# A change to a kernel

A Trainium2 kernel in raw Bass. Each change is traced through the code before it is run; then its result is given, and at the end why.

## The inputs

From the reference program:

~~~python
D_MODEL = 1024
BATCH = 1
SEQ = 256
DEPTH = 2
DH = 64
QBLK = 128
NSA_HEADS = 8
NSA_GROUPS = 2
NSA_R = NSA_HEADS // NSA_GROUPS
L_CMP = 32
D_CMP = 16
CMP_HIDDEN = 128
L_SLC = 64
N_SEL = 8
WINDOW = 512
MLA_HEADS = 4
MLA_NOPE = 64
MLA_ROPE = 32
MLA_V = 64
MLA_Q_LORA = 384
MLA_KV_LORA = 128
ROPE_THETA = 10000.0
FOX_HEADS = 4
XA_HEADS = 4
MEM_LEN = 256
D_FF = 4 * D_MODEL
T5_BUCKETS = 32
T5_MAX_DIST = 128
NSA_W = NSA_HEADS * DH
NSA_KV = NSA_GROUPS * DH
MLA_W = MLA_HEADS * MLA_V
FOX_W = FOX_HEADS * DH
XA_W = XA_HEADS * DH
IN_SIZES = (NSA_W, NSA_KV, NSA_KV, NSA_KV, NSA_KV, NSA_KV, NSA_KV, 3 * NSA_HEADS,
            MLA_Q_LORA, MLA_KV_LORA, MLA_ROPE,
            FOX_W, FOX_W, FOX_W, FOX_HEADS)
N_IN = sum(IN_SIZES)
DN_ALPHA = (2 * DEPTH) ** 0.25
DN_BETA = (8 * DEPTH) ** -0.25
LN_EPS = 1e-5
RMS_EPS = 1e-6
NEG = -1e30
FORCE = 1e4
BRANCH_W = D_MODEL // 2
N_BRANCHES = 3
POOL_WINDOWS = (2, 4, 8, 16)
POOL_GROUPS = 4
RET_HEADS = 4
RET_CHUNK = 128
def setup_inputs(seed=0):
    out = dict(first_inputs(seed))
    for name, value in second_inputs(seed + 1).items():
        if name != "x":
            out[name + "_2"] = value
    return out
def setup_inputs(seed=0):
    import zlib
    import numpy as np
    out = dict(_drawn_inputs(seed))
    spreads = {}
    factors = {'cmp_pe': 6.588,
     'mla_q_norm': 8.0,
     'mla_kv_norm': 8.0,
     'b_ada_2': 4.66,
     'pool_scale_2': 3.999,
     'ret_norm_g_2': 6.827,
     'rwkv_w2_2': 7.319,
     'rwkv_a0_2': 7.826,
     'rwkv_k_k_2': 3.738,
     'rwkv_k_a_2': 3.877,
     'rwkv_ln_w_2': 7.105,
     'rwkv_ln_b_2': 43.423}
    for name, (base, spread) in spreads.items():
        noise = np.random.default_rng([zlib.crc32(name.encode()), seed]).standard_normal(out[name].shape)
        drawn = base * np.exp(spread * noise) if base else spread * noise
        out[name] = __import__('jax').numpy.asarray(drawn.astype(out[name].dtype))
    for name, factor in factors.items():
        out[name] = (out[name] * factor).astype(out[name].dtype)
    return out
~~~

## The kernel

This version passes the check below. Parts that the changes do not touch are left out, as marked.

~~~python
import collections
from contextlib import ExitStack
import numpy as np
import concourse.bass as bass
from concourse import mybir
F32 = mybir.dt.float32
I32 = mybir.dt.int32
F32R = mybir.dt.float32r
ALU = mybir.AluOpType
ACT = mybir.ActivationFunctionType
AX = mybir.AxisListType.X
L = 2
# ... lines 13 to 18 left out
    table, at = {}, 0
# ... lines 20 to 34 left out
def piece_keys():
    keys = []
    for l in range(L):
# ... lines 38 to 57 left out
SECOND = """rw6 rw0 rw1 rw2 rw3 rw4 rw5 rq0 rq1 rk0 rk1 u0 u1 rv0 rv1 rg0 rg1 pg0 pg1
         wg0 wg1 h0_0 h0_1 h0_2 h0_3 h1_0 h1_1 h1_2 h1_3 h2_0 h2_1 h2_2 h2_3 bw0_0 bw0_1 bw1_0 bw1_1
         bw2_0 bw2_1 out0 out1 out2 out3"""
LATER = FIRST.replace("misc fq", "fq misc")
PLAN = [(l, key, NARROW.get(key, PW)) for parts in ((FIRST, LATER), (SECOND, SECOND)) for l in range(L)
# ... lines 63 to 88 left out
    def now(self):
        return self.sem, self.n
# ... lines 91 to 101 left out
        self.e, self.met = e, {}
    def wait_ge(self, sem, n):
        if self.met.get(id(sem), 0) < n:
            self.met[id(sem)] = n
            self.e.wait_ge(sem, n)
# ... lines 107 to 154 left out
class Mem:
    def __init__(self, nc, ctx):
# ... lines 157 to 171 left out
        self.x3 = v(x, t=2, c=1024)
        self.small = sb(ctx, "small", 160)
        self.adac = sb(ctx, "adac", 48)
        self.v2 = sb(ctx, "v2", L * V2N)
# ... lines 176 to 178 left out
        self.cst = v(sb(ctx, "cst", 36 * L), l=L, c=36)
        s1 = ExitStack()
        S = lambda n, c: sb(s1, n, c)
# ... lines 182 to 188 left out
        self.v1 = S("v1", L * V1N)
# ... lines 190 to 222 left out
        self.hs = hs = S("hs", 384)
        self.hk4 = v(hs[:, 0:64], g=2, n=32)
        self.hv4 = v(hs[:, 64:320], g=2, j=4, n=32)
# ... lines 226 to 244 left out
        S = lambda n, c: sb(s2, n, c)
# ... lines 246 to 257 left out
        self.bt = v(S("bt_", 1024), c=4, n=256)
        self.kt = v(S("kt_", 1024), c=4, n=256)
# ... lines 260 to 265 left out
        self.sc2 = S("sc2", 160)
# ... lines 267 to 274 left out
        self.fgr = self.AR.rearrange("p c n a k -> p (c n a k)")[:, 0:1024]
        self.A2 = [None] * L
        zs = [None] * L
        for l in range(L):
# ... lines 279 to 363 left out
class Engines:
    def __init__(self, nc, ctx, A, out):
# ... lines 366 to 369 left out
        self.scr = nc.dram_tensor("scr", (8, 512), F32, kind="Internal").ap()
        self.sems = {n: sem(n + "_done") for n in ("tensor", "vector", "scalar", "gpsimd")}
        arrivals = ["xT0", "xT1", "fq half", "cg", "c", "v2", "pos", "freq", "c1", "v1", "oh", "x", "memT", "late", "fg", "rows",
                    "c2", "v2b", "scr", "toep", "out0", "out1", "uq", "w1k", "w1v", "xk", "xv"] + [f"piece{i}" for i in range(RAW)] \
            + [f"ada{i}" for i in range(ADA_SLOTS)]
        self.sems |= {n: sem(n + "_here") for n in arrivals}
        self.at = collections.defaultdict(lambda: (None, 0))
# ... lines 377 to 388 left out
def tensor_program(w, K):
    e, M, P, ps, at, done = w.e, K.mem, K.tensor, K.psum, K.at, K.done
# ... lines 391 to 399 left out
    def weights(l, key):
        return K.part(PIECE[l, key])
# ... lines 402 to 448 left out
    def wide(l, name, key, j, xT, x_at, first=True, last=True, tiles=(0, 1)):
        kh, ch = j // 2, j % 2
        hl = [v(h, k=4, c=512) for h in weights(l, key)]
        for i in tiles:
            t = ps.take(w, name, i, ch, l, keep=True) if first and kh == 0 else ps[name, i, ch, l]
# ... lines 454 to 458 left out
            if last and kh == 1:
                m.then_inc(*P(name, i, ch, l))
                ps.give(name, i, ch, l)
# ... lines 462 to 488 left out
    def queries(l, u, j):
        kind, i, p = u
        h = pair_heads(u)[j]
        tok = slice(i * 128, (i + 1) * 128)
        if kind[0] == "n":
            r = slice(64 * (h // 4), 64 * (h // 4) + 64)
# ... lines 495 to 497 left out
        r = slice(64 * (h % 2), 64 * (h % 2) + 64)
# ... lines 499 to 520 left out
        nt, S = key_tiles(u), M.Sr[slot(l, u)]
# ... lines 522 to 564 left out
    def job1(l, name):
# ... lines 566 to 625 left out
        elif name == "kc":
# ... lines 627 to 629 left out
            w.wait_ge(*at["hs", 0, l])
# ... lines 631 to 635 left out
            w.wait_ge(*at["hs", 1, l])
            for g in range(2):
                last = mm(t[:, g * 256:(g + 1) * 256], M.hs[:, 64 + 128 * g:192 + 128 * g],
                          w2v.unsqueeze(1).to_broadcast([128, 4, 64]), True, True)
            last.then_inc(*P("vc", l))
    def cmp_scores(l, i):
# ... lines 642 to 646 left out
        for j in range(4):
            for g in range(2):
                r = slice(64 * g, 64 * g + 64)
# ... lines 650 to 741 left out
    def cross(l):
# ... lines 743 to 768 left out
        for ch in range(2):
            cross_out(l, 1, ch)
# ... lines 771 to 792 left out
    def cross_out(l, i, ch):
        hl = [v(h, k=2, c=1024) for h in weights(l, "xo")]
        w.wait_ge(*at["xOT", i, l])
        t = ps.take(w, "xo", i, ch, l)
        for k in range(2):
            low_half(l, "xo", k, 2)
            last = mm3(t[:, :], [h[:, k, i * 128:(i + 1) * 128] for h in M.A1],
                       [h[:, k, ch * 512:(ch + 1) * 512] for h in hl], k == 0, k == 1)
        last.then_inc(*P("xo", i, ch, l))
    def mlp(l):
# ... lines 803 to 808 left out
        if l < L - 1:
# ... lines 810 to 814 left out
    for l in range(L):
# ... lines 816 to 819 left out
    def heads_of(h):
        return slice(64 * h, 64 * h + 64)
    def half(r):
        return slice(64 * r, 64 * r + 64)
# ... lines 824 to 843 left out
    def prepare(l, jobs):
# ... lines 845 to 854 left out
        for j in (6, 0, 1, 2, 3, 4, 5):
            nch = 2 if j < 6 else 1
            gemmT(l, ("rw", j), f"rw{j}", X, ("X", "h", l), widths=(128,) * nch, ncol=128 * nch)
            if j == 4:
                t = ps.take(w, "ksum", l)
                w.wait_ge(*at["kk2", l])
                for c in range(4):
                    last = mm(t[0:8, 0:256], M.hsel[:, c, :], M.kt[:, c, :], c == 0, c == 3)
# ... lines 863 to 891 left out
        turn_heads(l, (("bN",), ("kN",)), [t[:, :, 0:128] for t in (M.bt, M.kt)])
# ... lines 893 to 933 left out
        for i in range(2):
            t = ps.take(w, "ret", i, l)
            for h in range(4):
                w.wait_ge(*at["ST", h, l])
                o, c = t[:, h * 128:(h + 1) * 128], slice(h * 128, (h + 1) * 128)
# ... lines 939 to 1005 left out
    def chunk(l, i, jobs):
        Z = M.Z[l]
        key_scores(l, i, "GB", M.bt, (0, 1))
        key_scores(l, i, "GB", M.bt, (2, 3))
        ts = halves("LM", i, l)
        for r, q, k in crossed(4):
            h, c, tok = half(r), 2 * q + k // 2, slice(64 * (k % 2), 64 * (k % 2) + 64)
            last = mm(ts[q][h, 64 * k:64 * k + 64], M.AR[h, c, i, 0, tok], M.bt[h, c, i * 128:(i + 1) * 128][:, tok], True, True)
        made(last, "LM", i, l)
        jobs.fill()
        for lv in range(1, 6):
# ... lines 1017 to 1036 left out
            if lv == 4:
                key_scores(l, i, "GK", M.kt, (0, 1))
                key_scores(l, i, "GK", M.kt, (2, 3))
# ... lines 1040 to 1091 left out
    for l in range(L):
# ... lines 1093 to 1107 left out
def vector_program(w, K):
    e, M, V, ps, at, done = w.e, K.mem, K.vector, K.psum, K.at, K.done
    X, x3, xh3, small, ui = M.X, M.x3, M.xh3, M.small, M.ui
# ... lines 1111 to 1113 left out
    def split_to(n, half=1):
        while state["split"] <= min(2 * n + half, 2 * len(PLAN) - 1):
            m, h = divmod(state["split"], 2)
            state["split"] += 1
            if not low_on_pool(m):
                raw, (hi, lo), c = K.raw(m), K.part(m), PLAN[m][2] // 2
# ... lines 1120 to 1127 left out
    def bank(*name):
        w.wait_ge(*done[name if len(name) > 1 else name[0]])
        return ps[name]
# ... lines 1131 to 1135 left out
    def residual(l, name, i, ch):
        o, t = x3[:, i, ch * 512:(ch + 1) * 512], bank(name, i, ch, l)
        e.scalar_tensor_tensor(out=o, in0=o, scalar=ALPHA, in1=t[:, :], op0=ALU.mult, op1=ALU.add).then_inc(*V())
        ps.free((name, i, ch, l), V.now())
        w.wait_ge(*V.now())
        stats(i, ch)
    def stats(i, ch):
        q = 64 + 24 * i + 6 * ch
        e.bn_stats(small[:, q:q + 6], x3[:, i, ch * 512:(ch + 1) * 512]).then_inc(*V())
# ... lines 1145 to 1150 left out
    def normalize(l, n, i):
# ... lines 1152 to 1155 left out
        if i:
# ... lines 1157 to 1161 left out
            e.tensor_scalar(xh3[:, 1, 0:512], x3[:, 1, 0:512], s[:, 26:27], s[:, 31:32], ALU.subtract,
                            ALU.mult).then_inc(*V("xh", 1, 0, name, l))
    def add_and_norm(l, name, n, following):
        for i in range(2):
            for ch in range(2):
                residual(l, name, i, ch)
                if i and ch == 0:
# ... lines 1169 to 1211 left out
    def column(table, u):
        p = u[2]
        c = slice(p, p + 5, 4) if u[0][0] == "n" else slice(2 * p, 2 * p + 2)
# ... lines 1215 to 1223 left out
    def soften(l, u):
# ... lines 1225 to 1233 left out
        S = M.Sr[slot(l, u)][:, :, 0:nk]
        scale = float(96 ** -0.5) if u[0] == "m" else 0.125
        e.scalar_tensor_tensor(out=S, in0=b, scalar=scale, in1=mask_of(u), op0=ALU.mult, op1=ALU.add).then_inc(*V())
# ... lines 1237 to 1239 left out
        e.tensor_reduce(column(M.nmv, u), S, AX, ALU.max, negate=True).then_inc(*V("max", u, l))
# ... lines 1241 to 1308 left out
    def cmp_hidden(l, s_):
        t = bank(f"h{s_}", l)
        ga, gb, bias = M.hs[:, 320:350], M.hs[:, 352:382], M.hs[:, 350:351]
# ... lines 1312 to 1323 left out
    def cmp_active(l, s_):
        ga, gb = M.hs[:, 320:350], M.hs[:, 352:382]
# ... lines 1326 to 1328 left out
        if s_ == 0:
            e.tensor_tensor(M.hk4[:, :, 0:15], v(gb, g=2, n=15), v(ga, g=2, n=15), ALU.mult).then_inc(*V("hs", 0, l))
        else:
            for g in range(2):
                e.tensor_tensor(M.hv4[:, g, :, 0:15], gb[:, 15 * g:15 * g + 15].unsqueeze(1).to_broadcast([128, 4, 15]),
                                ga[:, 15 * g:15 * g + 15].unsqueeze(1).to_broadcast([128, 4, 15]),
                                ALU.mult).then_inc(*V("hs", 1, l))
# ... lines 1336 to 1441 left out
        e.tensor_tensor(v(M.xtmp, h=8, d=64), v(t[:, :], h=8, d=64), ri.unsqueeze(2).to_broadcast([128, 8, 64]),
                        ALU.mult).then_inc(*V())
# ... lines 1444 to 1467 left out
    def mixer(l):
# ... lines 1469 to 1490 left out
        for bq in (2, 1, 0):
            for j in range(4):
# ... lines 1493 to 1499 left out
                else:
                    tmp = M.Pr[k % 2]
                    k += 1
                    e.scalar_tensor_tensor(out=tmp, in0=g, scalar=1.0, in1=t[:, :], op0=ALU.add, op1=ALU.mult).then_inc(*V())
                    ps.free((("br", bq, j), l), V.now())
                    w.wait_ge(*V.now())
                    e.tensor_tensor(m, m, tmp, ALU.add).then_inc(*V("merged", bq, j, l))
# ... lines 1507 to 1527 left out
    def cross(l):
# ... lines 1529 to 1544 left out
        for ch in range(2):
            residual(l, "xo", 0, ch)
# ... lines 1547 to 1556 left out
    def angles():
        small_, cs, tmp = small, M.cs, M.Pr[0]
# ... lines 1559 to 1562 left out
        ang, rr = v(tmp[:, 0:128], t=2, d=64), v(tmp[:, 128:256], t=2, d=64)
# ... lines 1564 to 1609 left out
    def mlp(l):
# ... lines 1611 to 1632 left out
        if l < L - 1:
# ... lines 1634 to 1636 left out
        for ch in range(2):
            residual(l, "dn", 0, ch)
# ... lines 1639 to 1646 left out
    def last_norm(l, i):
# ... lines 1648 to 1650 left out
        for h in range(2):
            c = slice(512 * h, 512 * h + 512)
            e.scalar_tensor_tensor(out=x3[:, i, c], in0=x3[:, i, c], scalar=small[:, 24 + 2 * i:25 + 2 * i], in1=M.rows[:, c],
# ... lines 1654 to 1656 left out
        for h in range(2):
            c = slice(512 * h, 512 * h + 512)
            w.wait_ge(*begun[h])
            e.scalar_tensor_tensor(out=x3[:, i, c], in0=x3[:, i, c], scalar=small[:, 30 + i:31 + i],
                                   in1=M.rows[:, 1024 + 512 * h:1536 + 512 * h], op0=ALU.mult, op1=ALU.add).then_inc(
                *V("x done", i, h, 0))
    def sum_squares(b, i):
        w.wait_ge(*at["squares", i, b])
        q = small[:, 36 + 2 * i:38 + 2 * i]
        e.scalar_tensor_tensor(out=M.sc2[:, 2 + i:3 + i], in0=q[:, 0:1], scalar=1e-6, in1=q[:, 1:2], op0=ALU.add,
                               op1=ALU.add).then_inc(*V("rvar", i, b))
    def scale_rows(b, i):
        w.wait_ge(*at["rrstd", i, b])
        e.tensor_scalar(M.Z[b].xs[:, i, 0:512], x3[:, i, 0:512], M.sc2[:, 4 + i:5 + i], None, ALU.mult).then_inc(
# ... lines 1671 to 1678 left out
    def low_of(b, i, q):
        n_ = slice(i * 128, (i + 1) * 128)
# ... lines 1681 to 1698 left out
    for l in range(L):
# ... lines 1700 to 1703 left out
    sc2 = M.sc2
# ... lines 1705 to 1746 left out
    def headnorm(banks, name, n, d, eps, dsts):
        nh = n * len(banks)
        st, mv = sc2[:, 48:48 + 6 * nh], sc2[:, 100:100 + 2 * nh]
        mv2 = mv.rearrange("p (h a) -> p h a", a=2)
        va, rv = sc2[:, 120:120 + nh], sc2[:, 130:130 + nh]
# ... lines 1752 to 1772 left out
    def prepare(l, jobs):
# ... lines 1774 to 1783 left out
        for j in (6, 0, 1, 2, 3, 4, 5):
# ... lines 1785 to 1797 left out
            if j in (2, 3):
                w.wait_ge(*V.now())
                for c in (2 * j - 4, 2 * j - 3):
                    e.tensor_scalar(M.bt[:, c, :], M.k4[:, c, :], second_vectors(l, "kk")[:, c:c + 1], None, ALU.mult).then_inc(
# ... lines 1802 to 1806 left out
        for cp in range(2):
            t = bank("kn", cp, l)
            o = M.bt[:, 2 * cp:2 * cp + 2, :]
# ... lines 1810 to 1814 left out
        lw, cu, aa, r4, k4, v4, ee, bt, kt = M.lw, M.cu, M.aa, M.r4, M.k4, M.v4, Z.ee, M.bt, M.kt
# ... lines 1816 to 1818 left out
        e.tensor_tensor(kt, bt, aa, ALU.mult).then_inc(*V("bt a", l))
        for c in range(4):
            for i in range(2):
                n_ = slice(i * 128, (i + 1) * 128)
# ... lines 1823 to 1826 left out
        sS, mid = sc2[:, 36:40], sc2[:, 40:48]
# ... lines 1828 to 1846 left out
        e.scalar_tensor_tensor(out=ar_a, in0=spl(lw), scalar=-1.0, in1=spl(bt), op0=ALU.mult, op1=ALU.mult).then_inc(*V("ar a", l))
        w.wait_ge(*at["e-", l])
        w.wait_ge(*V.now())
        e.tensor_tensor(bt, kt, ee, ALU.mult).then_inc(*V("b", l))
        w.wait_ge(*at["kd", l])
        w.wait_ge(*V.now())
        e.tensor_tensor(kt, k4, ee, ALU.mult).then_inc(*V("k", l))
# ... lines 1854 to 1916 left out
    def turn_y(l, i):
        n_ = slice(i * 128, (i + 1) * 128)
        w.wait_ge(*at["scaled", l])
        for q in range(2):
            t = bank("wT", q, i, l)
            e.tensor_tensor(M.bt[:, 2 * q:2 * q + 2, n_], v(t[:, 0:256], c=2, n=128), M.sgW[:, 2 * q:2 * q + 2, n_],
# ... lines 1923 to 1925 left out
        e.tensor_tensor(M.sgW[:, :, n_], M.bt[:, :, n_], M.bon[:, :, n_], ALU.add).then_inc(*V("oW", i, l))
    def rwkv_low(l, i):
        n_ = slice(i * 128, (i + 1) * 128)
# ... lines 1929 to 1935 left out
    def chunk(l, i, jobs):
# ... lines 1937 to 1943 left out
        else:
            w.wait_ge(*done["chunk", 0, l])
            w.wait_ge(*V.now())
        key_scores(l, i, "GB", Z.GB)
        for q in range(2):
            keep_where(lev(M.sl), Z.LM[:, 4 * q:4 * q + 4, :], part("LM", q, i, l)).then_inc(*V())
            ps.free(("LM", q, i, l), V.now())
        w.wait_ge(*V.now())
        for q in range(2):
            gs = slice(4 * q, 4 * q + 4)
            e.tensor_tensor(Z.MM[:, gs, 0, :], Z.GBd[:, gs, 0:64], lev(M.lev[:, 0, :]), ALU.mult).then_inc(*V())
            e.tensor_tensor(Z.MM[:, gs, 1, :], Z.LM[:, gs, :], lev(M.lev1t), ALU.mult).then_inc(*V("MM", q, 0, i, l))
        jobs.fill()
        for lv in range(1, 6):
            for q in range(2):
                t = part("t1", q, lv, i, l)
                if lv > 1:
                    w.wait_ge(*done["mm", 1, lv - 1, i, l])
                e.tensor_tensor(Z.T1[:, 4 * q:4 * q + 4, :], t, lev(M.lev[:, lv, :]), ALU.mult).then_inc(*V("T1", q, lv, i, l))
                ps.free(("t1", q, lv, i, l), V.now())
            if lv == 5:
                if i == 0:
                    w.wait_ge(*at["GK zero", l])
                key_scores(l, i, "GK", Z.GK)
            jobs.fill()
            for q in range(2):
                t = v(bank("mm", q, lv, i, l)[:, :], g=4, a=2, k=64)
                m = Z.MM[:, 4 * q:4 * q + 4]
                if lv < 5:
                    e.tensor_tensor(m, m, t, ALU.add).then_inc(*V("MM", q, lv, i, l))
                else:
                    e.tensor_tensor(m[:, :, 0, :], m[:, :, 0, :], t[:, :, 0, :], ALU.add).then_inc(*V("MM", q, lv, i, l))
                ps.free(("mm", q, lv, i, l), V.now())
            if (i, lv) == (0, 1):
                gate_affine(l)
            if (i, lv) == (1, 2):
                turn_y(l, 0)
            if (i, lv) == (1, 3):
                rwkv_low(l, 0)
            if lv < 5:
                jobs.fill()
        cols = lambda name, q, *rest: v(bank(name, q, *rest)[:, 0:128], c=2, d=64)
        for q in range(2):
            t = v(bank("W", q, i, l)[:, 0:256], c=2, s=2, d=64)
            e.tensor_copy(Z.Wn[:, 2 * q:2 * q + 2], t).then_inc(*V("Wn", 0, i, l))
            ps.free(("W", q, i, l), V.now())
        jobs.fill()
        solved(l, i, 0)
        jobs.fill()
        for q in range(2):
            o = Z.Wn[:, 2 * q:2 * q + 2, 1, :]
            e.tensor_tensor(o, o, cols("C", q, i, l), ALU.add).then_inc(*V("Wn", 1, i, l))
            ps.free(("C", q, i, l), V.now())
        jobs.fill()
        solved(l, i, 1)
        if i == 0:
            w.wait_ge(*at["sS", l])
            for q in range(2):
                t = bank("S1", q, l)
                e.tensor_tensor(M.S1[:, 2 * q:2 * q + 2, :], v(t[:, 0:128], c=2, d=64),
                                sc2[:, 36 + 2 * q:38 + 2 * q].unsqueeze(2).to_broadcast([128, 2, 64]), ALU.mult).then_inc(*V("S1", l))
                ps.free(("S1", q, l), V.now())
        w.wait_ge(*done["chunk", i, l])
# ... lines 2007 to 2025 stand in the diff
        for i in range(2):
            chunk(l, i, jobs)
        turn_y(l, 1)
        V.mark("v", "end2", l)
        rwkv_low(l, 1)
        V.mark("A2", l, 0)
        V.mark("A2", l, 1)
        jobs.rest()
        for j in range(4):
            merge(l, 2, j)
            if j == 1:
                split_to(PIECE[l, "out1"])
        for j in range(4):
# ... lines 2039 to 2056 stand in the diff
    state = {"split": 0}
    def act(o, a, f, **k):
        return e.activation(o, a, f, **k)
    def copy(o, a):
        return e.activation(o, a, ACT.Copy)
    def split_to(n, half=1):
        while state["split"] <= min(2 * n + half, 2 * len(PLAN) - 1):
            m, h = divmod(state["split"], 2)
            state["split"] += 1
            raw, hi, c = K.raw(m), K.part(m)[0], PLAN[m][2] // 2
            w.wait_ge(*at["fq half" if (m, h) == (PIECE[0, "fq"], 0) else ("piece", m)])
            if m >= SPLIT and h == 0:
                w.wait_ge(*done["piece", m - SPLIT])
            copy(hi[:, h * c:h * c + c], raw[:, h * c:h * c + c]).then_inc(*S("hi", m, h))
    def use(l, key):
        split_to(ahead(PIECE[l, key]))
    def use_half(l, name):
        key, m = name.split(".")
        split_to(PIECE[l, key] + 1 + int(m))
    def bank(*name):
        w.wait_ge(*done[name if len(name) > 1 else name[0]])
        return ps[name]
    def copy_out(l, name, dst, src):
        copy(dst, src).then_inc(*S(name, l))
        ps.free((name, l), S.now())
    def layernorm(l, n):
        name = f"ln{n}"
        if n == 0:
            w.wait_ge(*done["OT", 3, l])
        else:
            w.wait_ge(*done["T", f"ln{n - 1}", l, 3])
            w.wait_ge(*at["x", f"ln{n - 1}", l])
        for i, h in ((0, 0), (0, 1), (1, 1)):
            c = slice(512 * h, 512 * h + 512)
            w.wait_ge(*at["shift", name, i, l])
            act(xh3[:, i, c], x3[:, i, c], ACT.Identity, scale=small[:, 30 + i:31 + i], bias=small[:, i:i + 1]).then_inc(
                *S("xh", i, h, name, l))
    def turned(src, dst, g, b, raws):
        def take(c):
            t = bank(*src, c // 2)
            raw = v(raws[c // 2], c=2, n=256)
            for m in range(2):
                act(raw[:, m, :], t[:, m * 256:(m + 1) * 256], ACT.Identity, scale=g[:, c + m:c + m + 1],
                    bias=b[:, c + m:c + m + 1]).then_inc(*S())
            ps.free((*src, c // 2), S.now())
        def high(c):
            if c % 4:
                w.wait_ge(*S.now())
            else:
                w.wait_ge(*at[("Xraw",) + dst + (c // 2,)])
            copy(X[0][:, c:c + 2, :], v(raws[c // 2], c=2, n=256)).then_inc(*S(*(("Xhi",) + dst + (c // 2,))))
        take(2)
        high(0)
        high(2)
        take(6)
        high(4)
        high(6)
    def norm_turned(l, n):
        lo = V1N * l
        g = M.v1[:, lo + V1O["lng"][0] + 8 * n:lo + V1O["lng"][0] + 8 * n + 8]
        b = M.v1[:, lo + V1O["lnb"][0] + 8 * n:lo + V1O["lnb"][0] + 8 * n + 8]
        w.wait_ge(*at["v1"])
        turned(("T", f"ln{n}", l), ("X", f"ln{n}", l), g, b, M.raws + M.Pr[0:2])
    def turned_weights(l, u):
# ... lines 2121 to 2152 left out
    def small_gates(l):
        az = v(small[:, 48:56], t=2, h=4)
        w.wait_ge(*at["absz", l])
        act(az, az, ACT.Exp, scale=-1.0).then_inc(*S())
# ... lines 2157 to 2160 left out
        act(M.gt, M.misc[:, :, 32:56], ACT.Tanh, scale=0.5).then_inc(*S("tanh gt", l))
    spans = ((0, 384, 384), (384, 512, 128))
    def latent_squares(l):
        w.wait_ge(*at["cq0", l])
        w.wait_ge(*at["cq1", l])
        for i in range(2):
            for m, (a, b, n) in enumerate(spans):
                act(M.xtmp[:, a:b], M.cq[:, i, a:b], ACT.Square, scale=float(n ** -0.5),
                    accum_out=small[:, 32 + 2 * i + m:33 + 2 * i + m]).then_inc(*S("sumsq", l))
                w.wait_ge(*S.now())
    def latent_rows(l):
        w.wait_ge(*at["crstd", l])
        for i in range(2):
            for m, (a, b, n) in enumerate(spans):
                act(M.cq[:, i, a:b], M.cq[:, i, a:b], ACT.Copy, scale=small[:, 36 + 2 * i + m:37 + 2 * i + m]).then_inc(
                    *S("cn", l))
    def job1(l, name):
# ... lines 2178 to 2191 left out
        elif "." in name:
            use_half(l, name)
            if name[0] == "g" and name[5] == "1":
                key, b, j = name[0:4], int(name[1]), int(name[3])
                act(M.gates1[:, b, 2 * j:2 * j + 2, :], v(bank(key, l)[:, :], c=2, n=256), ACT.Tanh, scale=0.5).then_inc(
# ... lines 2197 to 2200 left out
        elif name in ("h0", "h1"):
            gb = M.hs[:, 352:382]
            w.wait_ge(*at["gelu in", int(name[1]), l])
            act(gb, gb, ACT.Tanh, scale=0.7978845608028654).then_inc(*S("gelu tanh", int(name[1]), l))
# ... lines 2205 to 2244 left out
        latent_squares(l)
        attention(l, "n")
        attention(l, "m")
        turn_out(l, 4)
        use(l, "br3")
        use(l, "br2")
        w.wait_ge(*done["g2_3", l])
        merged_high(l, 0)
        use(l, "br0")
        merged_high(l, 1)
        merged_high(l, 2)
        use(l, "br1")
        merged_high(l, 3)
        for j in range(4):
            use(l, f"mix{j}")
    def merged_high(l, j):
        w.wait_ge(*at["merged", 0, j, l])
        copy(X[0][:, 2 * j:2 * j + 2, :], M.mg[:, 2 * j:2 * j + 2, :]).then_inc(*S("mghi", l, j))
    def cross(l):
        split_to(PIECE[l, "xq"])
        layernorm(l, 0)
        norm_turned(l, 0)
        copy_out(l, "xk", M.xk, v(bank("xk", l)[:, :], c=2, n=256))
        use(l, "xq")
        act(M.xq, v(bank("xq", l)[:, :], c=2, n=256), ACT.Copy, scale=0.125).then_inc(*S("xq", l))
        ps.free(("xq", l), S.now())
        split_to(PIECE[l, "up0"])
        u = attention_units("x")
        for k in range(3):
            exponentials(l, u[k])
        turned_weights(l, u[1])
        exponentials(l, u[3])
        turned_cross(l, 0)
        turned_weights(l, u[3])
        turned_cross(l, 1)
        layernorm(l, 1)
        norm_turned(l, 1)
    def turned_cross(l, i):
        copy(M.A1[0][:, 0:2, i * 128:(i + 1) * 128], v(bank("xOT", i, l)[:, 0:256], c=2, n=128)).then_inc(*S("xOThi", i, l))
    def mlp(l):
        for g in range(4):
            for j in range(4 * g, 4 * g + 4):
                use(l, f"up{j}")
                t = bank(("up", j), l)
                hv = v(M.raws[j % 2], c=2, n=256)
                if j >= 2:
                    w.wait_ge(*at["h", l, (j - 2) // 4, (j - 2) % 4])
                act(hv, v(t[:, :], c=2, n=256), ACT.Relu).then_inc(*S("relu", j, l))
                if j == 0:
                    w.wait_ge(*at["c", l])
                    for h in range(2):
                        act(M.Sr[h].rearrange("p j k -> p (j k)"), M.crow[:, 512 * h:512 * h + 512], ACT.Tanh,
                            scale=0.5).then_inc(*S("tanh c", l))
                ps.free((("up", j), l), S.now())
                w.wait_ge(*at["square", j, l])
                copy(M.A1[0][:, 2 * (j % 4):2 * (j % 4) + 2, :], hv).then_inc(*S("hhi", j, l))
            for j in range(4):
                use(l, f"dn{j}_{g}")
                if (l, g, j) == (0, 1, 0):
                    w.wait_ge(*at["angles"])
                    act(M.cs[:, 1], v(M.Pr[0][:, 0:128], t=2, d=64), ACT.Sin).then_inc(*S())
                    w.wait_ge(*at["turned angles"])
                    act(M.cs[:, 0], v(M.Pr[0][:, 128:256], t=2, d=64), ACT.Sin).then_inc(*S("cs"))
        if l < L - 1:
# ... lines 2309 to 2316 stand in the diff
                accum_out=small[:, 36 + 2 * i + h:37 + 2 * i + h]).then_inc(*S("squares", i, b))
    def scale_rows(b, i):
        w.wait_ge(*at["rrstd", i, b])
        act(M.Z[b].xs[:, i, 512:1024], x3[:, i, 512:1024], ACT.Copy, scale=M.sc2[:, 4 + i:5 + i]).then_inc(*S("xs", i, 1, b))
    def modulate(b, i):
        c_ = M.cst[:, b, :]
        w.wait_ge(*at["cst", b])
        t, raw = bank("T", "h", b, i, 1), v(M.Z[b].turn[2 * i + 1], c=4, n=128)
        for c in range(4):
            act(raw[:, c, :], t[:, c * 128:(c + 1) * 128], ACT.Identity, scale=c_[:, 12 + c:13 + c],
                bias=c_[:, 4 + c:5 + c]).then_inc(*S("Xraw", "h", b, i, 1))
        ps.free(("T", "h", b, i, 1), S.now())
    def high_of(b, i, q):
        w.wait_ge(*(at["Xraw", "h", b, i, q]))
        copy(X[0][:, 4 * q:4 * q + 4, i * 128:(i + 1) * 128], v(M.Z[b].turn[2 * i + q], c=4, n=128)).then_inc(
            *S("Xhi", "h", b, i, q))
    def enter(b):
        if b:
            squares(b, 0)
            split_to(PIECE[b, "rw6"])
        else:
            split_to(PIECE[b, "rw6"])
            squares(b, 0)
        scale_rows(b, 0)
        split_to(PIECE[b, "rw0"])
        modulate(b, 0)
        squares(b, 1)
        high_of(b, 0, 0)
        scale_rows(b, 1)
        high_of(b, 0, 1)
        modulate(b, 1)
        for q in range(2):
            high_of(b, 1, q)
    for j in range(4):
        if j == 2:
            split_to(PIECE[0, "fq"], 0)
        w.wait_ge(*at[f"xT{j // 2}"])
        copy(X[0][:, 2 * j:2 * j + 2, :], M.xTr[:, 2 * j:2 * j + 2, :]).then_inc(*S("Xhi", "in", j))
    for l in range(L):
        mixer(l)
        cross(l)
        mlp(l)
    S.mark("s", "first block")
    def begins(what, l):
        w.wait_ge(*done[what, l])
        for q in "vg":
            w.wait_ge(*at[q, what, l])
    def job2(l, name):
        if name[0] == "h":
            use_half(l, name)
            if name[5] == "1":
                b, j, key = int(name[1]), int(name[3]), name[0:4]
                t = bank(key, l)
                begins("ph3", l)
                act(M.gates2[:, b, 2 * j:2 * j + 2, :], v(t[:, :], c=2, n=256), ACT.Tanh, scale=0.5).then_inc(*S("gates2", l))
                ps.free((key, l), S.now())
        elif name == "pr":
            w.wait_ge(*done["X read", l])
            w.wait_ge(*at["oP", l])
            for q in range(2):
                copy(X[0][:, 2 * q:2 * q + 2, :], M.sgP[:, 2 * q:2 * q + 2, :]).then_inc(*S("PRhi", q, l))
            w.wait_ge(*at["oR", l])
            for q in range(2):
                copy(X[0][:, 4 + 2 * q:6 + 2 * q, :], M.sgR[:, 2 * q:2 * q + 2, :]).then_inc(*S("PRhi", 2 + q, l))
        elif name[0:2] == "bw":
            use_half(l, name)
        elif name[0:2] in ("rg", "pg", "wg"):
# ... lines 2384 to 2387 left out
            act(o, v(t[:, :], c=2, n=256), ACT.Tanh, scale=0.5).then_inc(*S("silu", name, l))
# ... lines 2389 to 2393 left out
    def prepare(l, jobs):
# ... lines 2395 to 2400 left out
        for j in (6, 0, 1, 2, 3, 4, 5):
            nch = 2 if j < 6 else 1
            use(l, f"rw{j}")
            if j == 4:
                w.wait_ge(*at["kk", l])
                act(M.kt, M.bt, ACT.Square).then_inc(*S("kk2", l))
# ... lines 2407 to 2418 left out
        for cp in range(2):
            for n, dst, hb in (("lw", M.lw, c_[:, 24:28]), ("aa", M.aa, c_[:, 28:32])):
                t = bank(n, cp, l)
                for m in range(2):
                    c = 2 * cp + m
                    act(dst[:, c, :], t[:, m * 256:(m + 1) * 256], ACT.Tanh, scale=0.5, bias=hb[:, c:c + 1]).then_inc(
# ... lines 2425 to 2429 left out
        sS, ee = M.sc2[:, 36:40], Z.ee
# ... lines 2431 to 2433 left out
        act(ee, M.cu, ACT.Exp).then_inc(*S("e+", l))
        jobs.fill()
        split_to(PIECE[l, "rv0"])
        w.wait_ge(*at["ar r", l])
        act(ee, M.cu, ACT.Exp, scale=-1.0).then_inc(*S("e-", l))
        w.wait_ge(*at["lw in", l])
        act(M.lw, M.lw, ACT.Exp).then_inc(*S("e lw", l))
        for _ in range(3):
            jobs.fill()
        S.mark("s", "ph2", l)
        for i in range(2):
            copy(M.vN[:, i, :], bank("vN", i, l)[:, :]).then_inc(*S("vN", i, l))
            ps.free(("vN", i, l), S.now())
        for n, dst in (("bN", M.bN), ("kN", M.kN)):
            copy(dst, bank(n, l)[:, :]).then_inc(*S(n, l))
            ps.free((n, l), S.now())
        jobs.fill()
        jobs.need("u1")
        begins("ph2", l)
        copy(Z.dT[:, 0:2, :], v(bank("pool", 0, l)[:, :], c=2, n=256)).then_inc(*S("dT", 0, l))
        ps.free(("pool", 0, l), S.now())
        for i in range(2):
            copy(Z.qTr[:, :, i * 128:(i + 1) * 128], v(bank("qT", i, l)[:, :], h=4, n=128)).then_inc(*S("qT", i, l))
            ps.free(("qT", i, l), S.now())
        jobs.fill()
        jobs.fill()
        w.wait_ge(*at["rot", l])
        for hf in range(2):
            copy(M.grow[:, hf * 512:(hf + 1) * 512], bank("grow", hf, l)[:, :]).then_inc(*S("grow", l))
            ps.free(("grow", hf, l), S.now())
        jobs.need("rv1")
        jobs.fill()
        jobs.fill()
        jobs.need("rg0", "rg1", "pg0", "pg1")
        S.mark("s", "ph3", l)
    def rwkv_high(l, i):
        n_ = slice(i * 128, (i + 1) * 128)
        w.wait_ge(*at["oW", i, l])
        copy(M.A2[l][0][:, :, n_], M.sgW[:, :, n_]).then_inc(*S("A2hi", i, l))
    for l in range(L):
        lnw = V2N * l + V2O["lnw"][0]
        jobs = Jobs(jobs2(), lambda name: job2(l, name))
        prepare(l, jobs)
        for i in range(2):
            for n in range(SLOTS):
                jobs.fill()
                if (i, n) == (0, 3):
                    w.wait_ge(*at["gated", l])
                    for c in range(4):
                        act(M.sgW[:, c, :], M.sgW[:, c, :], ACT.Copy, scale=M.v2[:, lnw + c:lnw + c + 1]).then_inc(*S("scaled", l))
                if (i, n) == (1, 5):
                    rwkv_high(l, 0)
        jobs.fill()
        rwkv_high(l, 1)
        S.mark("s", "end2", l)
        jobs.rest()
        for hf in range(2):
            split_to(PIECE[l, f"bw2_{hf}"])
            for j in (2 * hf, 2 * hf + 1):
                w.wait_ge(*at["merged2", 2, j, l])
                w.wait_ge(*done["PR read", l])
                copy(X[0][:, 2 * j:2 * j + 2, :], v(M.mgx[j], c=2, n=256)).then_inc(*S("mghi2", l, j))
            if hf == 0:
# ... lines 2497 to 2504 stand in the diff
    state = {"split": 0}
    def split_to(n):
        while state["split"] <= min(n, len(PLAN) - 1):
            m = state["split"]
            state["split"] += 1
            if low_on_pool(m):
                raw, (hi, lo), c = K.raw(m), K.part(m), PLAN[m][2] // 2
                for h in range(2):
                    w.wait_ge(*at["hi", m, h])
                    for a in range(h * c, h * c + c, 512):
                        o = slice(a, min(a + 512, h * c + c))
                        e.tensor_tensor(lo[:, o], raw[:, o], f32(hi[:, o]), ALU.subtract).then_inc(*G("low", m, h))
    def use(l, key):
        split_to(ahead(PIECE[l, key]))
    def use_half(l, name):
        key, m = name.split(".")
        split_to(PIECE[l, key] + 1 + int(m))
    def root(o, a, n):
        return e.tensor_tensor(o, a, M.negh.to_broadcast([128, n]), ALU.pow)
    def load_rows(l, n):
        e.dma_start(M.rows.rearrange("p (a c) -> p a c", a=2), A["lnrow"][l, n].partition_broadcast(128)).then_inc(
            *here["rows"]("rows", n, l))
    def job1(l, name):
        key = PROJ_T.get(name) or PROJ_N.get(name) or name
        if "." in name:
            use_half(l, name)
        elif (l, key) in PIECE:
            use(l, key)
    def layernorm(l, n):
        for i in range(2):
            w.wait_ge(*at["var", f"ln{n}", i, l])
            root(small[:, 30 + i:31 + i], small[:, 28 + i:29 + i], 1).then_inc(*G("rstd", f"ln{n}", i, l))
    def norm_rows(l, n):
        w.wait_ge(*((at["low", PIECE[l, "xo"], 1], at["ada sum", l, ADA - 1])[n] if n < 2 else at["low", PIECE[l + 1, "fv"], 1]))
        w.wait_ge(*at["rows", n, l])
        for i in range(2):
            w.wait_ge(*at["xh", i, 1, f"ln{n}", l])
            for h in range(2):
                c = slice(512 * h, 512 * h + 512)
                e.tensor_tensor(x3[:, i, c], xh3[:, i, c], M.rows[:, c], ALU.mult).then_inc(*G())
                w.wait_ge(*G.now())
                e.tensor_tensor(x3[:, i, c], x3[:, i, c], M.rows[:, 1024 + 512 * h:1536 + 512 * h],
                                ALU.add).then_inc(*G("x", f"ln{n}", l))
        if n < 2:
            w.wait_ge(*G.now())
            load_rows(l, n + 1)
    def mixer(l):
        steps = fills(l)
        if l:
            w.wait_ge(*at["o", "n", 1, l - 1])
            w.wait_ge(*done["OT", 3, l - 1])
        e.memset(M.hs, 0.0).then_inc(*G())
        e.memset(M.Pc, 0.0).then_inc(*G("zeroed", l))
        w.wait_ge(*at["v1"])
        w.wait_ge(*G.now())
        e.memset(M.dup[:, :, 2, :], 0.0).then_inc(*G())
        w.wait_ge(*G.now())
        for s_ in range(2):
            at_ = V1N * l + V1O["pe"][0] + 16 * s_
            e.tensor_copy(M.dup[:, s_, 2, 0:32:2], M.v1[:, at_:at_ + 16]).then_inc(*G("pe", l))
        if l == 0:
            w.wait_ge(*at["table"])
            e.dma_start(K.scr, M.hid[0:8, 1024:1536]).then_inc(*here["scr"]("scr"))
            w.wait_ge(*at["scr"])
            row = K.scr[0, 0:256]
# ... lines 2570 to 2587 left out
    for l in range(L):
# ... lines 2589 to 2593 left out
        if l < L - 1:
            layernorm(l, 2)
            norm_rows(l, 2)
    def row_scale(b, i):
        w.wait_ge(*at["rvar", i, b])
        root(M.sc2[:, 4 + i:5 + i], M.sc2[:, 2 + i:3 + i], 1).then_inc(*G("rrstd", i, b))
    def last_scale(i):
        w.wait_ge(*at["var", "ln2", i, L - 1])
        root(small[:, 30 + i:31 + i], small[:, 28 + i:29 + i], 1).then_inc(*G("rstd", "ln2", i, L - 1))
# ... lines 2603 to 2632 left out
    def headnorm(nh, *name):
        w.wait_ge(*at["hvar", *name])
        root(sc2[:, 130:130 + nh], sc2[:, 120:120 + nh], nh).then_inc(*G("hrstd", *name))
    for l in range(L):
# ... lines 2637 to 2656 left out
        w.wait_ge(*at["bt a", l])
# ... lines 2658 to 2696 left out
    for i in range(2):
        row_scale(L, i)
def sync_program(w, K):
    e, M, at, done, A, here = w.e, K.mem, K.at, K.done, K.A, K.here
    state = {"piece": 0}
    def load_to(n):
        while state["piece"] <= min(n, len(PLAN) - 1):
            m = state["piece"]
            state["piece"] += 1
            if m >= RAW:
                w.wait_ge(*at["low", m - RAW, 1])
            l, key, width = PLAN[m]
            a = PW // 2 if m == PIECE[0, "fq"] else 0
            e.dma_start(K.raw(m)[:, a:width], A["w"][PK[l, key], :, a:width]).then_inc(*here[f"piece{m % RAW}"]("piece", m))
    def load(name, dst, src, *step):
        e.dma_start(dst, src).then_inc(*here[name](*(step or (name,))))
    def load_ada(l, t):
        load(f"ada{t % ADA_SLOTS}", M.ada[t % ADA_SLOTS], A["ada"][l, t], "ada", l, t)
    load("xT0", M.xTr[:, 0:4, :], A["xT"][:, 0:4, :])
    load_to(0)
    load("fq half", K.raw(PIECE[0, "fq"])[:, 0:PW // 2], A["w"][PK[0, "fq"], :, 0:PW // 2])
    load("xT1", M.xTr[:, 4:8, :], A["xT"][:, 4:8, :])
    load_to(2)
    load("cg", M.cg, A["cg"])
    load("v2", M.v2, A["v2"])
    load("pos", M.posi.bitcast(I32), A["pos"])
    load("freq", M.freq, A["c2"][:, C2O["freq"][0]:C2O["freq"][1]])
    load("c1", M.c1, A["c1"])
    load("oh", M.hid[:, 0:648], A["oh"])
    for l in range(L):
        load_to(PIECE[l, "fv"] + 2)
        if l == 0:
            w.wait_ge(*at["X", "in", 3])
        else:
            w.wait_ge(*done["piece", PIECE[l - 1, "dn3_3"]])
        load("w1k", M.w1k, A["w1"][l, 0], "w1k", l)
        load("uq", M.uq, A["uq"][l], "uq", l)
        load("w1v", M.w1v, A["w1"][l, 1], "w1v", l)
        if l == 0:
            load("x", M.x3, A["x"])
        load_to(PIECE[l, "mix3"])
        w.wait_ge(*at["merged", l])
        load("memT", M.memT, A["memT"], "memT", l)
        for n, dst in (("xk", M.xkw), ("xv", M.xvw)):
            load(n, dst, v(A["w"][PK[l, n]], k=8, n=256), n + "w", l)
        load_to(PIECE[l, "xo"])
        load("c", M.crow, A["c"].partition_broadcast(128), "c", l)
        for t in range(2):
            load_ada(l, t)
        load_to(PIECE[l, "up0"])
        w.wait_ge(*done["xv", 1, l])
        for t in range(2, 8):
            load_ada(l, t)
        for t in range(16):
            load_to(PIECE[l, "up0"] + t + 6)
            w.wait_ge(*at["ada sum", l, t])
            load_ada(l, t + 8)
    for l in range(L):
        load_to(PIECE[l, "rv1"] + 3)
        for n in ("ar a", "e-", "kd", "bt a"):
            w.wait_ge(*at[n, l])
        load("late", M.late, A["c2"][:, C2O["dm"][0]:C2N], "late", l)
    load_to(PIECE[L - 1, "out2"])
    w.wait_ge(*done["end2", L - 1])
    w.wait_ge(*at["v", "end2", L - 1])
# ... lines 2762 to 2771 stand in the diff
        for program in (tensor_program, vector_program, scalar_program, gpsimd_program, sync_program):
            program(Port(Count()), K)
        K.at, K.done = ({k: a for k, a in t.items() if a[0] is not None} for t in (K.at, K.done))
        K.restart()
        block = ctx.enter_context(nc.Block())
        @block.tensor
        def _(e):
            tensor_program(Port(e), K)
        @block.vector
        def _(e):
            vector_program(Port(e), K)
        @block.scalar
        def _(e):
            scalar_program(Port(e), K)
        @block.gpsimd
        def _(e):
            gpsimd_program(Port(e), K)
        @block.sync
        def _(e):
            sync_program(Port(e), K)
def constants():
    f = np.float32
    P = 128
    p = np.arange(P)
    cg = np.zeros((P, CGN), f)
    def put(arr, table, name, val):
        arr[:, table[name][0]:table[name][1]] = np.asarray(val, f).reshape(val.shape[0], -1) if hasattr(val, "shape") else val
    incl = (p[:, None] <= p[None, :]).astype(f)
    strict = (p[:, None] < p[None, :]).astype(f)
    put(cg, CGO, "ident", np.eye(P, dtype=f))
    put(cg, CGO, "blk", (p[:, None] // 64 == p[None, :] // 64).astype(f))
    put(cg, CGO, "ui", np.concatenate([incl, np.ones((P, P), f)], 1))
    put(cg, CGO, "hsel", np.stack([p[:, None] // 64 + 2 * c == np.arange(8)[None, :] for c in range(4)], 1).astype(f))
    put(cg, CGO, "negh", -0.5)
    put(cg, CGO, "one", 1.0)
    put(cg, CGO, "valid", np.stack([p >= 31, p >= 0], 1).astype(f))
    c1 = np.zeros((P, C1N), f)
    cm = np.zeros((P, 256), f)
    cm[:, 128:] = np.where(p[None, :] > p[:, None], f(NEG), f(0))
    put(c1, C1O, "cm", cm)
    bdm = np.zeros((4, 32, 4, 64), f)
    for j in range(4):
        bdm[j, :15, j, :] = 1
    put(c1, C1O, "bdm", bdm.reshape(P, 256))
    pos = np.arange(256, dtype=f)
    inv = (f(10000.0) ** (-np.arange(16, dtype=f) / f(16))).astype(f)
    ang = (pos[:, None] * inv[None, :]).astype(f)
    nat = lambda a: a.reshape(2, P, -1).transpose(1, 0, 2).reshape(P, -1)
    put(c1, C1O, "rcos", nat(np.cos(ang)))
    put(c1, C1O, "rsin", nat(np.sin(ang)))
    oh = np.zeros((P, 648), f)
    for j in range(511):
        d = 255 - 0 - j
        d = 255 - j
        if d < 0:
            oh[32, j] = NEG
        else:
            if d < 16:
                bk = d
            else:
                bk = min(31, 16 + int(np.float32(np.log(np.float32(d) / np.float32(16))) / np.float32(np.log(8.0)) * np.float32(16)))
            oh[bk, j] = 1.0
    oh[32, 512:520] = 1.0
# ... lines 2835 to 2862 left out
        M = ((j[:, None] <= i[None, :]) & (j[:, None] > i[None, :] - w)) / np.minimum(i + 1, w)[None, :] \
# ... lines 2864 to 2870 left out
def host_layout(I):
# ... lines 2872 to 2881 left out
    nq, nkc, nvc, nks, nvs, nkw, nvw, ng, cq, ckv, kr, fq, fk, fv, ff = [slice(o[i], o[i + 1]) for i in range(15)]
    r = np.cumsum([0, 512, 512, 512, 512, 512, 512, 1664, 512, 3072])
    v1 = np.zeros((128, L, V1N), f)
    v2 = np.zeros((128, L, V2N), f)
    v2b = np.zeros((L, 128, 1024), f)
    uq, w1, ada = np.zeros((L, 128, 1664), f), np.zeros((L, 2, 128, PW), f), np.zeros((L, ADA, 128, 1024), f)
    cat = lambda *a: np.concatenate(a, axis=1)
    for l in range(L):
# ... lines 2890 to 2910 left out
        for j in range(4):
            r_, c_ = slice(512 * (j // 2), 512 * (j // 2) + 512), slice(512 * (j % 2), 512 * (j % 2) + 512)
# ... lines 2913 to 2979 left out
~~~

## The check

Each version is built for the chip and then run in the instruction-level simulator with its race detector on. The run must end, and the outputs must be finite and agree with the reference within bounds. A version can fail by a data race, a semaphore race, a deadlock, NaN or inf, wrong values, a read of memory that it has not written, or a refusal by the build. The simulator fills memory that was never written with NaN and refuses most reads of bytes that still belong to an earlier tile.

## Change 1, to the kernel above

~~~diff
--- before.py
+++ after.py
@@ -2007,19 +2007,21 @@
         headnorm([("y", q, i, l) for q in range(2)], ("y", i, l), 4, 64, 64e-5,
                  [v((M.bN, M.kN)[i][:, 256 * q:256 * q + 256], h=4, d=64) for q in range(2)]).then_inc(*V("yW", i, l))
         jobs.fill()
+    def spare(i, ch):
+        return (M.bt, M.kt)[ch].rearrange("p c n -> p (c n)")[:, 512 * i:512 * i + 512]
     def combine(l, i, ch):
-        t, tmp = bank("out", i, ch, l), (M.bt, M.kt)[ch].rearrange("p c n -> p (c n)")[:, 512 * i:512 * i + 512]
+        t, tmp = bank("out", i, ch, l), spare(i, ch)
         w.wait_ge(*at["grow", l])
         e.tensor_tensor(tmp, t[:, :], M.grow[:, ch * 512:(ch + 1) * 512], ALU.mult).then_inc(*V())
         ps.free(("out", i, ch, l), V.now())
         o = x3[:, i, ch * 512:(ch + 1) * 512]
         w.wait_ge(*V.now())
         e.tensor_tensor(o, o, tmp, ALU.add).then_inc(*V("x done", i, ch, l + 1))
-    def finish(i):
-        w.wait_ge(*at["rrstd", i, L])
+    def gain(i, ch):
         w.wait_ge(*at["fg"])
-        e.scalar_tensor_tensor(out=x3[:, i, :], in0=x3[:, i, :], scalar=sc2[:, 4 + i:5 + i], in1=M.fgr, op0=ALU.mult,
-                               op1=ALU.mult).then_inc(*V("out", i))
+        w.wait_ge(*V.now())
+        e.tensor_tensor(spare(i, ch), x3[:, i, ch * 512:(ch + 1) * 512], M.fgr[:, ch * 512:(ch + 1) * 512],
+                        ALU.mult).then_inc(*V("gained", i, ch))
     for l in range(L):
         jobs = Jobs(jobs2(), lambda name: job2(l, name))
         prepare(l, jobs)
@@ -2039,18 +2041,22 @@
             use(l, f"out{j}")
         for ch in range(2):
             combine(l, 0, ch)
+            if l == L - 1:
+                gain(0, ch)
         sum_squares(l + 1, 0)
         if l < L - 1:
             scale_rows(l + 1, 0)
             split_to(PIECE[l + 1, "rw6"])
         combine(l, 1, 0)
         if l == L - 1:
-            finish(0)
+            gain(1, 0)
         combine(l, 1, 1)
         if l < L - 1:
             enter(l + 1)
+    gain(1, 1)
     sum_squares(L, 1)
-    finish(1)
+    w.wait_ge(*at["rrstd", 1, L])
+    e.tensor_scalar(x3[:, 1, 0:512], spare(1, 0), sc2[:, 5:6], None, ALU.mult).then_inc(*V("out", 1, 0))
 def scalar_program(w, K):
     e, M, S, ps, at, done = w.e, K.mem, K.scalar, K.psum, K.at, K.done
     X, x3, xh3, small = M.X, M.x3, M.xh3, M.small
@@ -2309,8 +2315,8 @@
             split_to(PIECE[l + 1, "fq"])
             layernorm(l, 2)
             norm_turned(l, 2)
-    def squares(b, i):
-        for h in range(2):
+    def squares(b, i, hs=(0, 1)):
+        for h in hs:
             c = slice(512 * h, 512 * h + 512)
             w.wait_ge(*at["x done", i, h, b])
             act(M.mt[:, c] if b else xh3[:, i, c], x3[:, i, c], ACT.Square, scale=1 / 32,
@@ -2497,8 +2503,18 @@
                 split_to(PIECE[l, "out1"])
         for j in range(4):
             use(l, f"out{j}")
-    for i in range(2):
-        squares(L, i)
+    def finish(i, ch):
+        o = x3[:, i, ch * 512:(ch + 1) * 512]
+        w.wait_ge(*at["gained", i, ch])
+        w.wait_ge(*at["rrstd", i, L])
+        act(o, (M.bt, M.kt)[ch].rearrange("p c n -> p (c n)")[:, 512 * i:512 * i + 512], ACT.Copy,
+            scale=M.sc2[:, 4 + i:5 + i]).then_inc(*S("out", i, ch))
+    squares(L, 0)
+    squares(L, 1, (0,))
+    finish(0, 0)
+    finish(0, 1)
+    squares(L, 1, (1,))
+    finish(1, 1)
 def gpsimd_program(w, K):
     e, M, G, ps, at, done, A, here = w.e, K.mem, K.gpsimd, K.psum, K.at, K.done, K.A, K.here
     x3, xh3, small, sc2 = M.x3, M.xh3, M.small, M.sc2
@@ -2762,10 +2778,14 @@
     load("fg", M.fgr, A["fg"].partition_broadcast(128))
     load_to(len(PLAN))
     for i in range(2):
-        w.wait_ge(*at["out", i])
-        load(f"out{i}", K.out[:, i, :], M.x3[:, i, :])
-    for n in ("scr", "out0", "out1"):
-        w.wait_ge(*at[n])
+        for ch in range(2):
+            c = slice(512 * ch, 512 * ch + 512)
+            w.wait_ge(*at["out", i, ch])
+            load(f"out{i}", K.out[:, i, c], M.x3[:, i, c], f"out{i}", ch)
+    w.wait_ge(*at["scr"])
+    for i in range(2):
+        for ch in range(2):
+            w.wait_ge(*at[f"out{i}", ch])
 def build(nc, A, out):
     with ExitStack() as ctx:
         K = Engines(nc, ctx, A, out)
~~~

### Trace

1. Hunks in order.
- Vector, first: `finish` goes. `spare(i, ch)` names half i of `M.bt` or `M.kt`, and `gain(i, ch)` writes x3 times `M.fgr` there, marked "gained".
- Vector, second: gains follow each last-layer `combine`, and the tail scales `x3[:, 1, 0:512]` from `spare(1, 0)` with `sc2[:, 5:6]`, marked ("out", 1, 0).
- Scalar, first: `squares` takes `hs`.
- Scalar, second: `finish(0,0)`, `finish(0,1)` and `finish(1,1)` write x3 from spare, marked "out".
- Sync: four half-row stores replace two. Both halves of row i use semaphore `out{i}`, and the steps are ("out0", 0), ("out0", 1), ("out1", 0), ("out1", 1). Final waits cover each.

2. Does the gain overwrite a `tmp` still in use? In `combine(l, 0, 0)`, tmp is `bt` columns 0:512. The product is waited for by `w.wait_ge(*V.now())`, then the add reads tmp. `gain(0, 0)` begins with its own `w.wait_ge(*V.now())`, which covers that add, before writing the same columns. That wait also covers the new x3 half that it reads.

3. Do the four spares overlap? `spare(0,0)` is bt 0:512, `spare(0,1)` is kt 0:512, `spare(1,0)` is bt 512:1024, and `spare(1,1)` is kt 512:1024. `gain(1, 0)` writes bt 512:1024 while the scalar engine may read bt 0:512. The ranges are disjoint.

4. Who writes `M.fgr` before `gain` reads it? `load("fg", M.fgr, ...)` on sync, and `gain` has `w.wait_ge(*at["fg"])`. This wait now comes before `combine(l, 0, 1)`, earlier than the old one. Could it block the load it waits for? Before the combines, the vector program runs `use(l, f"out{j}")` to out3, the final piece. Pieces after out2 are loaded by `load_to(len(PLAN))`, issued after the fg load. So fg is already issued when vector arrives, and nothing in its path needs a later gain.

5. Scalar tail against vector tail, for a cycle.
- `squares(L, 0)` needs x done (0,0) and (0,1), from the first two combines.
- `squares(L, 1, (0,))` needs x done (1,0). Vector first runs `sum_squares(l + 1, 0)`, which waits for squares of row 0, already issued on scalar ahead of it.
- `finish(0, 0)` needs gained (0,0) and rrstd (0, L). The latter is gpsimd's `row_scale(L, 0)` after rvar.
- `squares(L, 1, (1,))` needs x done (1,1) from `combine(l, 1, 1)`, which does not wait for scalar's finish.
- The last pair follows rrstd (1, L), after `sum_squares(L, 1)`.

The order has no cycle.

6. Does the split `squares` leave `at["squares", 1, L]` at too low a value? Both calls use the key ("squares", 1, L), and the second happens last. The Count pass runs the scalar program to its end before the vector program is emitted, so the value covers h = 1. Scalar's queue is strict FIFO, and the count covers h = 0 too. `accum_out` goes to small 38 and 39, which are distinct.

7. Can x3 be overwritten under a reader? `finish(0, ch)` writes row 0 after rrstd (0, L), which follows both row-0 squares, and after "gained", which follows vector's read. For (1, 0), vector's final `tensor_scalar` waits for rrstd (1, L), behind both row-1 squares. Its read of `spare(1, 0)` needs `gain(1, 0)` complete: waits on `V.now()` inside `combine(l, 1, 1)` and `gain(1, 1)` come after it. The two engines write different halves.

8. Operands: ACT Copy with a [128, 1] scale already appears in `scale_rows`. `tensor_scalar` with `sc2[:, 5:6]` is SBUF only. Shapes are 128 by 512 throughout. Where `M.mt` lies is in lines left out.

9. The stores. `load(f"out{i}", K.out[:, i, c], M.x3[:, i, c], f"out{i}", ch)` waits for `at["out", i, ch]`, so the source is written: (0,0), (0,1) and (1,1) by scalar, (1,0) by vector. Destinations are disjoint halves.

10. What do the store semaphores count? `load` ends in `here[name](*step)`, and the name is "out0" for both halves. With the usual DMA increment of 16, ("out0", 0) is 16 and ("out0", 1) is 32. Between the two stores the queue waits only for `at["out", 0, 1]`, a scalar completion. Nothing waits for the first store to land, so both can be in flight on one semaphore.

11. The end waits are `for ch in range(2): w.wait_ge(*at[f"out{i}", ch])`: out0 >= 16, then >= 32. `Port.wait_ge` drops a wait only where a value at least as high was met, so the wait for 16 is emitted. Which increments meet it? Either store's 16, or a mix of their partial +1s. The Trainium skill's DMA page states that two DMAs in flight sharing one semaphore can pass an intermediate wait before the first has landed, and that completion is not FIFO per issuing engine. Issue order on sync therefore does not settle it.

12. Is this harmless because 32 follows? For data, yes: 32 means both landed. But the wait for 16 is itself one that different, unordered increments can meet. out1 repeats it. Elsewhere the printed loads avoid this: "fq half" has its own semaphore beside `piece`, and a raw slot is reloaded only after `at["low", m - RAW, 1]`.

13. Weighing: memory ordering, values and progress close in steps 2 to 9. What stays open is the intermediate wait on out0 (then out1), present on every schedule because no line orders the two stores' completions. The forecast is a semaphore race report at those final waits. The doubt is whether the detector orders completions of one queue's stores.

Verdict before the run: it fails with a semaphore race (chance of passing: 17 in 100).

### Result

The version failed with a semaphore race.

~~~text
SemaphoreRace: SP (I-19301) waits for semaphore $124 out0_here >= 16, which can be met by SP (I-19291) (incremented it to 16) and also by SP (I-19293) (incremented it to 32): on hardware the wait may pass after either.
~~~

## Trying a fix

Steps 10 to 12 already found this fault. In the message, SP I-19301 is the final wait `out0_here >= 16`, and I-19291 and I-19293 are the two row-0 stores, either of which can meet it. A repair must drop that partial count; `out1` needs the same.

~~~diff
--- before.py
+++ after.py
@@ -2785,6 +2785,5 @@
     w.wait_ge(*at["scr"])
     for i in range(2):
-        for ch in range(2):
-            w.wait_ge(*at[f"out{i}", ch])
+        w.wait_ge(*at[f"out{i}", 1])
 def build(nc, A, out):
     with ExitStack() as ctx:
~~~

Each output semaphore now has one wait, for 32. Both stores of its row must give all their increments to reach that total, whichever lands first, and nothing increments the semaphore later. All four half-row stores stay covered before the program ends. The patch adds no semaphore, buffer or dependency. The remaining risk is a second fault hidden by the first, such as an overlap of `M.mt`, whose placement is not printed; steps 5 and 7 held on the printed lines. Chance of passing: 91 in 100.

The patched version passed the check.

The pass confirms that the reported race is gone and that the final waits for 32 still complete; the patched version was not run on a chip. The patch only quiets the check: the old program waited for 32 straight after 16, so it ended on the same condition. It gives up no overlap. The cause's "must drop that partial count" is too strong: a semaphore for each store, or a wait between the two, would also do.

## Why change 1 failed

The rule: an increment that a wait does not count is safe when it is ordered after that wait, or after the increments that the wait counts. The second store's increment is ordered after neither, and the Trainium skill's DMA page says that completion is not FIFO per issuing engine. Before the change each row had one store on its semaphore, so no wait stood below its total. On a chip, the early wait could pass on mixed increments, yet the next wait for 32 follows and no instruction acts on 16 alone. By the code only the checker objects; not run on a chip.

The trace in hindsight. The forecast was right. Steps 10 and 11 decided it, and they hold. Step 10's "usual DMA increment of 16" was assumed, since the counting code is left out; the message settles it. Step 12 weighed the matter rightly too: the data was safe and the wait for 16 alone was open to objection.

One step goes beyond the printed lines. Step 4's "Pieces after out2 are loaded by `load_to(len(PLAN))`, issued after the fg load" is right about out3. Its "So fg is already issued when vector arrives" supposes that `use(l, "out3")` reaches out3's half; `ahead` is left out, so that is a guess. The patched version's pass settles that no deadlock follows there. Step 13's doubt about one queue's ordering is settled by the message.

To carry over. When one DMA store is split into several on the same semaphore, check every wait on it: a wait below the total, with the stores unordered, can be met by either. Wait only for the total, give each store its own semaphore, or wait for the first store before issuing the second.
